# A change to a kernel

A Trainium2 kernel in raw Bass. Each change is traced through the code before it is run; then its result is given, and at the end why.

## The inputs

From the reference program:

~~~python
D_MODEL = 1024
BATCH = 1
SEQ = 256
DEPTH = 2
ATTN_HEADS = 8
HEAD_DIM = 64
ATTN_WIDTH = ATTN_HEADS * HEAD_DIM
CONV_GROUPS = 8
CONV_WIDTH = D_MODEL - ATTN_WIDTH
CONV_KERNEL = 31
MIX_IN = 3 * ATTN_WIDTH + 2 * CONV_WIDTH
ROPE_THETA = 10000.0
MOBA_BLOCK = 256
MOBA_TOPK = 3
MOBA_Q_CHUNK = 32
PEER_HEADS = 8
PEER_NKEYS = 128
PEER_EXPERTS = PEER_NKEYS * PEER_NKEYS
PEER_QDIM = 256
PEER_HALF = PEER_QDIM // 2
PEER_TOPK = 16
PEER_TOK_CHUNK = 128
DEEPNORM_ALPHA = (2 * DEPTH) ** 0.25
DEEPNORM_BETA = (8 * DEPTH) ** -0.25
LN_EPS = 1e-5
kernel_name = "hymba_moba_conformer_peer_deepnorm"
_drawn_inputs = setup_inputs
def setup_inputs(seed: int = 0) -> dict:
    key = jax.random.key(seed)
    ks = jax.random.split(key, 16)
    f32 = jnp.float32
    x = jax.random.normal(ks[0], (BATCH, SEQ, D_MODEL), f32)
    col_scale = jnp.concatenate([
        jnp.ones((2 * ATTN_WIDTH,), f32),
        jnp.full((ATTN_WIDTH,), DEEPNORM_BETA, f32),
        jnp.ones((2 * CONV_WIDTH,), f32)])
    w_in = jax.random.normal(ks[1], (DEPTH, D_MODEL, MIX_IN), f32) * D_MODEL ** -0.5 * col_scale
    conv_w = jax.random.normal(ks[2], (DEPTH, CONV_KERNEL, CONV_WIDTH), f32) * CONV_KERNEL ** -0.5
    conv_b = 0.01 * jax.random.normal(ks[3], (DEPTH, CONV_WIDTH), f32)
    conv_ln_g = 1.0 + 0.01 * jax.random.normal(ks[4], (DEPTH, CONV_WIDTH), f32)
    conv_ln_b = 0.01 * jax.random.normal(ks[5], (DEPTH, CONV_WIDTH), f32)
    w_out = jax.random.normal(ks[6], (DEPTH, D_MODEL, D_MODEL), f32) * D_MODEL ** -0.5 * DEEPNORM_BETA
    ln1_g = 1.0 + 0.01 * jax.random.normal(ks[7], (DEPTH, D_MODEL), f32)
    ln1_b = 0.01 * jax.random.normal(ks[8], (DEPTH, D_MODEL), f32)
    peer_wq = jax.random.normal(ks[9], (DEPTH, D_MODEL, PEER_HEADS * PEER_QDIM), f32) * D_MODEL ** -0.5
    peer_keys = jax.random.normal(ks[10], (DEPTH, PEER_HEADS, 2, PEER_NKEYS, PEER_HALF), f32) * PEER_HALF ** -0.5
    peer_u = jax.random.normal(ks[11], (DEPTH, PEER_EXPERTS, D_MODEL), f32) * D_MODEL ** -0.5
    peer_v = jax.random.normal(ks[12], (DEPTH, PEER_EXPERTS, D_MODEL), f32) * DEEPNORM_BETA
    ln2_g = 1.0 + 0.01 * jax.random.normal(ks[13], (DEPTH, D_MODEL), f32)
    ln2_b = 0.01 * jax.random.normal(ks[14], (DEPTH, D_MODEL), f32)
    return {"x": x, "w_in": w_in, "conv_w": conv_w, "conv_b": conv_b,
            "conv_ln_g": conv_ln_g, "conv_ln_b": conv_ln_b, "w_out": w_out,
            "ln1_g": ln1_g, "ln1_b": ln1_b, "peer_wq": peer_wq, "peer_keys": peer_keys,
            "peer_u": peer_u, "peer_v": peer_v, "ln2_g": ln2_g, "ln2_b": ln2_b}
def setup_inputs(seed=0):
    import zlib
    import numpy as np
    out = dict(_drawn_inputs(seed))
    spreads = {}
    factors = {'conv_b': 2.841, 'conv_ln_g': 3.419, 'conv_ln_b': 3.476}
    for name, (base, spread) in spreads.items():
        noise = np.random.default_rng([zlib.crc32(name.encode()), seed]).standard_normal(out[name].shape)
        drawn = base * np.exp(spread * noise) if base else spread * noise
        out[name] = __import__('jax').numpy.asarray(drawn.astype(out[name].dtype))
    for name, factor in factors.items():
        out[name] = (out[name] * factor).astype(out[name].dtype)
    return out
~~~

## The kernel

This version passes the check below. Parts that the changes do not touch are left out, as marked.

~~~python
from contextlib import ExitStack
import numpy as np
import concourse.bass as bass
from concourse import mybir
P = 128
SEQ, D, DEPTH = 256, 1024, 2
HEADS, DH = 8, 64
AW = HEADS * DH
CW = D - AW
TAPS = 31
PH, NK, TOPK = 8, 128, 16
HC = 2 * PH
# ... lines 13 to 18 left out
KC = D // P
CT = CW // P
PAIRS = HEADS // 2
HALF = D // 2
AG0 = 0
# ... lines 24 to 28 left out
TILES = V0 + NK
# ... lines 30 to 32 left out
RAW_RING, UNIT_SLOTS, UNIT_SEMS = 8, 8, 4
EARLY = 4
# ... lines 35 to 39 left out
HI_LEAD, LO_LEAD = 3, 2
WHI_LEAD, WLO_LEAD = 2, 1
GROUP = 8
GROUPS = SEQ // GROUP
# ... lines 44 to 61 stand in the diff
TOP_GROUPS = 4
SUM_BEHIND = 4
AT_START, AT_NORM = (20, 4), (0, 44)
AHEAD_CLOCK, AT_NORM_AHEAD = (5, 26), (0, 0)
# ... lines 66 to 78 left out
V_RAW_GROUPS, V_SLOTS = 3, 4
# ... lines 80 to 83 left out
GATE_UNIT = 2.0 ** 15
SEG = NK // 2
WIDE, NARROW = 4, 4
# ... lines 87 to 93 stand in the diff
        self.per_layer, self.unit, self.primed = per_layer, unit, primed
        self.one = (self.sem, unit)
    def __call__(self, layer, k):
        return self.sem, (layer * self.per_layer + k + self.primed) * self.unit
class Steps:
    def __init__(self, engine, sem, base, per_turn):
        self.engine, self.sem, self.per_turn = engine, sem, per_turn
# ... lines 101 to 105 left out
    def settle(self, n=None):
        self.engine.wait_ge(self.sem, self.base + (self.n if n is None else n))
# ... lines 108 to 115 left out
def build(nc, x_in, stream, keys_t, conv_p, ln_p, rope, causal, x1_dram, out):
# ... lines 117 to 122 left out
    with ctx:
        start = (nc.sbuf_base + 31) // 32 * 32
        used = [start]
        def place(name, shape, dt=f32, at=None):
            size = int(np.prod(shape[1:])) * (2 if dt in (bf16, f16) else 4)
            if at is None:
                at = used[0]
# ... lines 130 to 180 left out
        def inside(name, at, shape, dt=f32):
            assert at + int(np.prod(shape[1:])) * 4 <= NK * SEQ * 4
            return place(name, shape, dt, at=act + at)
# ... lines 184 to 186 left out
        conv_sb = inside("conv_sb", 18944, [P, CT, TAPS + 3])
        u_pad = inside("u_pad", 19968, [P, CT, WINDOW])
        acc = inside("conv_acc", 24576, [P, CT, SEQ])
        xc = inside("conv_centred", 28672, [P, CT, SEQ])
        sq = inside("conv_squares", 32768, [P, CT, SEQ])
        sg = inside("sigmoid", 36864, [P, CT, SEQ])
        chunk_sums = inside("chunk_sums", 36864, [P, 2, SEQ])
        rstd = inside("conv_rstd", 40960, [P, 2, SEQ])
        q_sb = inside("q_rotated", 43008, [P, TT, AW])
        k_sb = inside("k_rotated", 47104, [P, TT, AW])
        m1, m2 = inside("rope_cos_part", 51200, [P, AW]), inside("rope_sin_part", 53248, [P, AW])
# ... lines 198 to 211 stand in the diff
        ln_spare = inside("ln_squares_unused", 86016, [P, D])
        v_raw = inside("v_raw", 8192, [P, V_RAW, D])
        v_sum = inside("v_sums", 8192 + V_RAW * D * 4, [P, TT, D])
# ... lines 215 to 247 left out
        strip_sum, strip_part = piece(STRIP), piece(STRIP)
        bank = [ctx.enter_context(nc.psum_tensor(f"bank{n}", [P, 512], f32)) for n in range(8)]
# ... lines 250 to 252 left out
        conv_banks = {1: bank[5], 2: bank[7], 3: bank[6]}
# ... lines 254 to 256 left out
        def signal(name, per_layer, unit=1, primed=0):
            return Signal(ctx, nc, name, per_layer, unit, primed)
# ... lines 259 to 280 left out
        tile_used = signal("tile_used", TILES, primed=RING)
# ... lines 282 to 288 left out
        conv_in = signal("conv_params_in", 1, 16)
# ... lines 290 to 292 left out
        sig_done, conv_u = signal("sigmoid_done", CT), signal("conv_u", CT)
# ... lines 294 to 301 left out
        mix_conv_hi, mix_conv = signal("mixed_conv_hi", CT), signal("mixed_conv", CT)
# ... lines 303 to 306 left out
        std_done, normed = signal("conv_std_done", 1), signal("conv_normed", CT)
        silu_done = signal("silu_done", CT)
# ... lines 309 to 311 left out
        x1_kept, x1_back = signal("x1_in_dram", TT, 16), signal("x1_back", TT, 16)
        u_kept = [signal(f"u_in_dram{n}", 1, 16) for n in range(SHIFTED)]
        shifted_in = [signal(f"shifted_u_in{n}", SHIFTS, 16) for n in range(SHIFTED)]
# ... lines 315 to 321 stand in the diff
        chosen, chosen_ps = signal("chosen", 1), signal("chosen_t_ps", TT)
        tables = signal("chosen_tables", TT)
        gelu_done = signal("gelu_done", NK, primed=RING)
# ... lines 325 to 334 left out
        def whole_number(column):
# ... lines 336 to 338 left out
        def raw_unit(q):
            first = 2 * q if 2 * q < EARLY else (2 * q - EARLY) % RAW_RING
# ... lines 341 to 348 left out
        def v_accs(g):
            first = 0 if g % 2 else 4
# ... lines 351 to 364 left out
        def _(sp):
# ... lines 366 to 374 left out
            turns = TILES // RING
            attn, conv = WO0 // RING, WO0 // RING + 1
            for layer in range(DEPTH):
                first = layer * turns
                if layer:
# ... lines 380 to 389 stand in the diff
                with sp.Fori(first + 1, first + attn) as turn:
                    for j in range(RING):
                        load(turn, turn, j)
                def load_half(f):
                    sp.dma_start(raw_of(f), stream[ds((layer * TILES + WQ0 + f) * P, P), :])\
                      .then_inc(*unit_loads(f // 2).one)
                for j in range(RING):
                    load(first + attn, first + conv, j)
                sp.wait_ge(*normed(layer, CT))
# ... lines 399 to 401 left out
                for j in range(RING):
                    load(first + conv, first + attn, j)
                for f in range(EARLY, HALF_TILES):
# ... lines 405 to 408 left out
                    elif f < EARLY + RAW_RING:
                        sp.wait_ge(*tile_used(layer, n - 3 * RING + 1))
# ... lines 411 to 447 left out
        def _(pool):
# ... lines 449 to 459 left out
            def diagonal(s):
                return ident[:, s * STRIP:(s + 1) * STRIP]
            pool.wait_ge(*consts_made(0, 1))
            nc.gpsimd.tensor_tensor(strip_sum[:, :], diagonal(0), diagonal(1), ALU.add)\
              .then_inc(*strips_summed.one)
            pool.wait_ge(*strips_summed(0, 1))
            nc.gpsimd.tensor_tensor(strip_part[:, :], strip_sum[:, :], diagonal(2), ALU.add)\
              .then_inc(*strips_summed.one)
            pool.wait_ge(*strips_summed(0, 2))
            nc.gpsimd.tensor_tensor(strip_sum[:, :], strip_part[:, :], diagonal(3), ALU.add)\
              .then_inc(*strips_summed.one)
            for layer in range(DEPTH):
                def unit_to_half(q):
                    slot = slice(q % UNIT_SLOTS, q % UNIT_SLOTS + 1)
                    pool.wait_ge(*bound_made(layer, q + 1))
# ... lines 475 to 480 stand in the diff
                                        ALU.add, ALU.max).then_inc(*w_made.one)
                nc.gpsimd.tensor_scalar(x_peak[:, 2:3], x_peak[:, 0:1], LN_REACH, x_peak[:, 1:2],
                                        ALU.mult, ALU.add).then_inc(*x_unit.one)
# ... lines 484 to 487 left out
                nc.gpsimd.tensor_scalar(whole_number(x_peak[:, 5:6]), whole_number(x_peak[:, 4:5]),
                                        -1.0, float(268 << 23), ALU.mult, ALU.add)\
                  .then_inc(*x_unit.one)
                nc.gpsimd.tensor_scalar(x_peak[:, 6:7], x_peak[:, 4:5], 2.0 ** -15, None,
                                        ALU.mult).then_inc(*x_unit.one)
                pool.wait_ge(*x_unit(layer, 4))
                nc.gpsimd.tensor_scalar(x_peak[:, 7:8], whole_number(x_peak[:, 6:7]),
                                        float(-63 << 23), None, ALU.add).then_inc(*x_unit.one)
                pool.wait_ge(*x_unit(layer, 5))
                for q in range(UNITS):
# ... lines 498 to 500 left out
                    nc.gpsimd.tensor_scalar(whole_number(from_half[:, slot]),
                                            whole_number(bound[:, slot]), x_peak[:, 7:8], None,
                                            ALU.add).then_inc(*back_made.one)
                pool.wait_ge(*reach_made(layer, 1))
                nc.gpsimd.tensor_scalar(w_unit[:, 3:4], whole_number(w_unit[:, 1:2]), -1.0,
                                        float(309 << 23), ALU.mult, ALU.add).then_inc(*w_made.one)
                pool.wait_ge(*u_top(layer, 1))
                pool.wait_ge(*w_made(layer, 2))
                nc.gpsimd.tensor_scalar(w_unit[:, 4:5], whole_number(w_unit[:, 2:3]), -1.0,
                                        w_unit[:, 3:4], ALU.mult, ALU.add).then_inc(*w_made.one)
# ... lines 511 to 515 left out
                nc.gpsimd.tensor_scalar(w_unit[:, 6:7], w_unit[:, 5:6], 1.0 / GATE_UNIT, None,
                                        ALU.mult).then_inc(*w_made.one)
# ... lines 518 to 530 left out
                def v_scale(g):
# ... lines 532 to 538 left out
                    nc.gpsimd.tensor_scalar(whole_number(v_back[:, v_slot(g)]),
                                            whole_number(v_bound[:, v_slot(g)]), w_unit[:, 7:8],
                                            None, ALU.add).then_inc(*v_back_made.one)
# ... lines 542 to 554 left out
        def _(act):
# ... lines 556 to 558 left out
            for layer in range(DEPTH):
                def head(turn, j, following=False):
# ... lines 561 to 567 left out
                    act.wait_ge(*tile_used(layer, RING * turn + (j - RING + 1)))
                    nc.scalar.activation(hi[:, j, :], raw[:, j, :], ACT.Copy).then_inc(*hi_done.one)
                def slot_of(f):
                    return slice(f // 2 % UNIT_SLOTS, f // 2 % UNIT_SLOTS + 1)
                def half_head(f):
                    n = WQ0 + f
                    act.wait_ge(*unit_made(layer, f // 2 + 1))
                    act.wait_ge(*tile_used(layer, n - RING + 1 if f else WO0))
                    nc.scalar.activation(half_parts(n)[:, 0, :], raw_of(f), ACT.Copy,
                                         scale=to_half[:, slot_of(f)]).then_inc(*hi_done.one)
# ... lines 578 to 589 left out
                def x_head(layer, done, t, c):
# ... lines 591 to 593 left out
                    if done:
                        act.wait_ge(*x_unit(layer, 4))
                        nc.scalar.activation(xt_half[:, here[0], here[1], here[2]], src, ACT.Copy,
                                             scale=x_peak[:, 5:6]).then_inc(*xt_hi.one)
# ... lines 598 to 600 left out
                def root(which, t):
                    act.wait_ge(*ln_meaned(layer, TT * which + t + 1))
                    nc.scalar.activation(ln_spare[:, :], res[:, t, :], ACT.Square,
                                         bias=ln_mean[:, t:t + 1],
# ... lines 605 to 607 left out
                    nc.scalar.activation(ln_std[:, t:t + 1], ln_squares[:, t:t + 1], ACT.Sqrt,
                                         scale=1.0 / D, bias=eps[:, :]).then_inc(*ln_root.one)
                if layer == 0:
                    act.wait_ge(*eps_made(0, 1))
                if layer == 0:
                    head(0, AG0)
# ... lines 614 to 617 left out
                for n in range(AG0 + (2 if layer else 1), AG0 + HI_LEAD):
                    head(0, n)
                def qk_transposed(c):
                    act.wait_ge(*qk_ps(layer, c + 1))
                    pairs = slice(2 * (c % 2), 2 * (c % 2) + 2)
                    src = acc_banks[c][:, :].rearrange("p (k t) -> p k t", k=2)
                    nc.scalar.activation((q_t, k_t)[c // 2][:, pairs, :], src, ACT.Copy)\
                      .then_inc(*qk_done.one)
# ... lines 626 to 633 stand in the diff
                    for s in range(SHIFTS):
                        act.dma_start(shifted[n][s * STRIP:(s + 1) * STRIP, :, 0:REACH[n]],
# ... lines 636 to 641 stand in the diff
                    if (n - AG0) % 2:
# ... lines 643 to 668 stand in the diff
                        qk_transposed(1)
                def sums_from_ps(which):
                    act.wait_ge(*sums_ps(layer, which + 1))
                    nc.scalar.activation(chunk_sums[:, which, :],
                                         sums_bank[:, which * SEQ:(which + 1) * SEQ], ACT.Copy)\
# ... lines 674 to 676 left out
                act.dma_start(ln1_g[:, :], ln_p[ds(layer * 4, 1), :].to_broadcast([P, D]))\
                   .then_inc(*ln1_in.one)
                act.dma_start(ln1_b[:, :], ln_p[ds(layer * 4 + 1, 1), :].to_broadcast([P, D]))\
# ... lines 680 to 688 left out
                def exps(g):
                    act.wait_ge(*max_done(layer, g + 1))
                    slot = g % PROBS_RING
                    for t, (c0, c1) in enumerate(((0, P), (P, 3 * P))):
                        nc.scalar.activation(pr[:, slot, c0:c1], score_banks[g % 2][:, c0:c1],
                                             ACT.Exp, scale=SCALE,
                                             bias=neg_max[:, 2 * g + t:2 * g + t + 1],
# ... lines 696 to 713 left out
                for c in range(CT):
                    act.wait_ge(*normed(layer, c + 1))
                    nc.scalar.activation(sq[:, c, :], xc[:, c, :], ACT.Silu,
                                         bias=conv_sb[:, c, TAPS + 2:TAPS + 3],
                                         scale=conv_sb[:, c, TAPS + 1:TAPS + 2])\
# ... lines 719 to 723 left out
                act.wait_ge(*tile_used(layer, WO0))
# ... lines 725 to 770 left out
                def score_group(c):
                    for t in range(TT):
                        act.wait_ge(*sp_ps(layer, TT * c + t + 1))
                        at = (t * HC + c * TOP_GROUPS) * NK
# ... lines 775 to 777 left out
                def query_out(n):
                    act.wait_ge(*tile_used(layer, n + 1))
# ... lines 780 to 802 left out
                def gelu(b):
                    f = U0 - WQ0 + b
                    act.wait_ge(*tile_used(layer, U0 + b + 1))
                    act.wait_ge(*back_made(layer, f // 2 + 1))
                    nc.scalar.activation(h[:, b * SEQ:(b + 1) * SEQ],
                                         ring_banks[b % RING][:, 0:SEQ], ACT.Gelu,
                                         scale=from_half[:, slot_of(f)]).then_inc(*gelu_done.one)
# ... lines 810 to 849 left out
                def w_head(i, j):
                    i, j = i + j // RING, j % RING
                    act.wait_ge(*tile_used(layer, RING * i + (V0 + j - RING + 1)))
                    nc.scalar.activation(ws[:, j, 0, :], h[:, ds(i * (RING * SEQ) + j * SEQ, SEQ)],
                                         ACT.Copy).then_inc(*whi_done.one)
                def first_w_heads():
                    act.wait_ge(*w_done(layer, GROUPS))
                    act.wait_ge(*squared(layer, UNITS))
                    for b in range(WHI_LEAD):
                        nc.scalar.activation(ws[:, b, 0, :], h[:, b * SEQ:(b + 1) * SEQ],
                                             ACT.Copy).then_inc(*whi_done.one)
# ... lines 861 to 865 left out
                def half_v_head(m):
                    n, g, slot = v_place(m)
                    act.wait_ge(*v_made(layer, g + 1))
                    act.wait_ge(*tile_used(layer, n - RING + 1))
                    nc.scalar.activation(half_w[:, slot, 0, :], v_raw_of(m), ACT.Copy,
                                         scale=v_to_half[:, v_slot(g)]).then_inc(*hi_done.one)
                def half_w_head(b):
                    act.wait_ge(*tile_used(layer, V0 + b - RING + 1))
                    nc.scalar.activation(w_half[:, b % RING, 0, :], h[:, b * SEQ:(b + 1) * SEQ],
                                         ACT.Copy).then_inc(*whi_done.one)
                def v_square(g, pair):
# ... lines 877 to 883 left out
                    first = RING * (g % V_RAW_GROUPS) + 2 * pair
                    column = 2 * (g % 2) + pair
# ... lines 886 to 932 left out
        def _(dve):
# ... lines 934 to 946 left out
            for layer in range(DEPTH):
# ... lines 948 to 973 left out
                def half_v_rest(m):
                    n, g, slot = v_place(m)
                    dve.wait_ge(*hi_done(layer, n + 1))
                    vec.scalar_tensor_tensor(half_w[:, slot, 1, :], v_raw_of(m),
                                             v_to_half[:, v_slot(g)], half_w[:, slot, 0, :],
                                             ALU.mult, ALU.subtract).then_inc(*lo_done[slot].one)
# ... lines 980 to 988 left out
                def v_sums_out(g, t):
                    done = 2 * TT * (g + 1)
                    if t == 0:
                        dve.wait_ge(*tile_used(layer, V0 + V_TILES + RING * (g + 1)))
# ... lines 993 to 1000 left out
                    for c in range(2):
# ... lines 1002 to 1004 left out
                        else:
                            vec.scalar_tensor_tensor(here, src, v_back[:, v_slot(g)], here,
                                                     ALU.mult, ALU.add).then_inc(*v_out.one)
                def add_x(t, before):
                    dve.wait_ge(*x1_back(layer, TT))
                    dve.wait_ge(*v_out(layer, before))
                    vec.scalar_tensor_tensor(v_sum[:, t, :], x[:, t, :], ALPHA, v_sum[:, t, :],
                                             ALU.mult, ALU.add).then_inc(*x_added.one)
# ... lines 1013 to 1030 left out
                def layer_norm(which, gain, shift, last):
# ... lines 1032 to 1043 left out
                    def centred_gain(t):
                        step.settle()
                        vec.tensor_scalar(ln_mean[:, t:t + 1], ln_sum[:, 2 * t:2 * t + 1],
                                          ln_sum[:, 2 * t + 1:2 * t + 2], -1.0 / D,
                                          ALU.add, ALU.mult).then_inc(*ln_meaned.one)
# ... lines 1049 to 1053 left out
                    def scaled_shift(t):
# ... lines 1055 to 1057 left out
                        for cols in halves:
                            vec.scalar_tensor_tensor(
                                x[:, t, cols], x[:, t, cols], ln_rstd[:, t:t + 1],
                                shift[:, cols], ALU.mult, ALU.add).then_inc(*last.one)
# ... lines 1062 to 1068 left out
                    dve.wait_ge(*tile_used(layer, (WQ0, TILES)[which]))
# ... lines 1070 to 1072 left out
                if layer == 0:
                    rest(0, AG0)
                    x_rests(0)
                    for t in range(TT):
                        dve.wait_ge(*x_loaded[t](0, 1))
                        dve.sem_inc(*x_ready.one)
                        dve.sem_inc(*x_ready.one)
                else:
# ... lines 1081 to 1105 stand in the diff
                            dve.wait_ge(*rotated(layer, before + t))
                        src = banks[t][:, :].rearrange("p (h a d) -> p h a d", a=2, d=DH // 2)
                        cos = rope_sb[:, t, 0, :][:, None, :].to_broadcast([P, HEADS, DH])
                        sin = rope_sb[:, t, 1, :].rearrange("p (a d) -> p a d", a=2)
                        m2v = m2[:, :].rearrange("p (h a d) -> p h a d", a=2, d=DH // 2)
                        step(vec.tensor_tensor(m1[:, :].rearrange("p (h d) -> p h d", d=DH),
                                               banks[t][:, :].rearrange("p (h d) -> p h d", d=DH),
                                               cos, ALU.mult))
                        for a in range(2):
                            step(vec.tensor_tensor(
                                m2v[:, :, a, :], src[:, :, 1 - a, :],
                                sin[:, a, :][:, None, :].to_broadcast([P, HEADS, DH // 2]),
                                ALU.mult))
# ... lines 1119 to 1149 stand in the diff
                                               ag_banks[c][0][:, 0:SEQ], sg[:, c, :], ALU.mult))
# ... lines 1151 to 1165 stand in the diff
                step.settle()
                dve.sem_inc(*acc_done.one)
                def row_maxima(g):
                    dve.wait_ge(*sc_ps(layer, g + 1))
                    for t, (c0, c1) in enumerate(((0, P), (P, 3 * P))):
                        step(vec.reduce_max(row_max[:, 2 * g + t:2 * g + t + 1],
                                            score_banks[g % 2][:, c0:c1], X))
                    step.settle()
                    vec.tensor_scalar(neg_max[:, 2 * g:2 * g + 2], row_max[:, 2 * g:2 * g + 2],
                                      -SCALE, None, ALU.mult).then_inc(*max_done.one)
# ... lines 1176 to 1196 left out
                dve.wait_ge(*tile_used(layer, QKV0 + KC))
                rotate(bank[2:4], k_sb, TT, (0,))
                dve.wait_ge(*mean_ps(layer, 1))
                vec.scalar_tensor_tensor(
                    xc[:, :, :], total_bank[:, None, 0:SEQ].to_broadcast([P, CT, SEQ]),
                    -float(TOTALS), acc[:, :, :], ALU.mult, ALU.add).then_inc(*centred.one)
# ... lines 1203 to 1294 left out
                for i in range(PH // PAIR_HEADS):
                    for e in range(PAIR_HEADS):
                        g0 = 2 * (PAIR_HEADS * i + e)
                        sums = comb[:, TT * e:TT * e + TT, :]
                        for cols, a0, n_a, n_b in ((slice(0, WIDE_SUMS), 0, WIDE, TOPK),
                                                   (slice(WIDE_SUMS, SUMS), WIDE, TOPK - WIDE,
                                                    NARROW)):
                            first = top_v[:, :, g0, a0:a0 + n_a]
                            second = top_v[:, :, g0 + 1, 0:n_b]
                            shape = [P, TT, n_a, n_b]
# ... lines 1305 to 1420 left out
                def one_hots(seg, i, k, slot=0):
                    one_hot = gate_slots[seg][slot][0]
                    tok = ds(i * (TURN_GROUPS * GROUP) + k * GROUP, GROUP)
                    shape = [P, GROUP, 3, SEG // 2, 2]
# ... lines 1425 to 1430 left out
                def gated(seg, i, k, slot=0):
                    one_hot, gated_a = gate_slots[seg][slot]
                    dve.wait_ge(*hot_done(layer, seg * GROUPS + TURN_GROUPS * i + (k + 1)))
                    vec.tensor_tensor(
# ... lines 1435 to 1440 left out
                        ALU.mult).then_inc(*gated_done.one)
                def gate_block(seg, i, k):
# ... lines 1443 to 1446 left out
                    scale = w_unit[:, 6:7] if seg else 1.0 / GATE_UNIT
# ... lines 1448 to 1524 left out
        def _(pe):
            mm = nc.tensor.matmul
            for _ in range(RING):
                pe.sem_inc(tile_used.sem, 1)
# ... lines 1529 to 1531 left out
            for layer in range(DEPTH):
# ... lines 1533 to 1544 left out
                def weight(part, slot, k):
# ... lines 1546 to 1551 left out
                def unit_sum(first, turn=0):
                    pe.wait_ge(*squared(layer, 2 * turn + (first + 1)))
                    if first > 2:
                        pe.wait_ge(*bound_made(layer, 2 * turn + first))
# ... lines 1556 to 1558 left out
                def tile_by_x(slot, dst, weight=weight, xt=xt, between=None):
# ... lines 1560 to 1566 left out
                    last.then_inc(*tile_used.one)
                def half_tile(slot, dst, between=None):
                    tile_by_x(slot, dst, half_weight, xt_half, between)
                def first_by_x(n0, dsts, done, ready, clock_products, weight=weight, xt=xt,
# ... lines 1571 to 1599 left out
                    for c in range(2):
                        pe.wait_ge(*xt_lo(layer, done + 2 + c + 1))
                        for n, dst in tiles:
# ... lines 1603 to 1606 left out
                            if ends:
                                last.then_inc(*tile_used.one)
                    for n, dst in tiles[1:] if between else tiles:
                        low_by_high(n, dst, True).then_inc(*tile_used.one)
                def tokens_by_tile(t, slot, stationary, chunks, banks, first, final):
                    for n, (k, col, c) in enumerate(chunks):
                        dst, cols = banks[c][:, :], slice(col, col + HALF)
                        begin = first and n < len(banks)
                        end = final and n >= len(chunks) - len(banks)
# ... lines 1616 to 1620 left out
                def by_tile(slot, stationary, chunks, banks, first, final):
                    for t in range(TT):
                        last = tokens_by_tile(t, slot, stationary, chunks, banks[t], first, final)
                    last.then_inc(*tile_used.one)
                def half_tokens(t, slot, columns, banks, first, final):
                    tok = slice(t * P, (t + 1) * P)
                    for c in columns:
                        dst, cols = banks[c][:, :], slice(c * HALF, (c + 1) * HALF)
# ... lines 1629 to 1635 left out
                def last_tiles(wait, stationary=None, behind_second=None):
# ... lines 1637 to 1650 left out
                    for c in range(2):
                        for j in range(RING):
                            last = piece_of(1, j, halves[c:c + 1])
                            if c == 1:
                                last.then_inc(*tile_used.one)
# ... lines 1656 to 1675 left out
                first_by_x(AG0, [ag_banks[0][e][:, 0:SEQ] for e in range(early)], 0, x_of_last,
                           AT_NORM if layer else AT_START)
                for n in range(AG0 + early, QKV0):
                    pe.wait_ge(*lo_done[n % RING](layer, n // RING + 1))
                    tile_by_x(n % RING, ag_banks[(n - AG0) // 2][(n - AG0) % 2][:, 0:SEQ])
# ... lines 1681 to 1687 stand in the diff
                                      shifted[n][:, b, SHIFTS * k:SHIFTS * k + SEQ],
                                      start=k == 0, stop=k == TAP_STEPS[n] - 1)
                    last.then_inc(*conv_ps.one)
                def qkv_half(n, t):
# ... lines 1692 to 1697 left out
                    if t == TT - 1:
                        last.then_inc(*tile_used.one)
# ... lines 1700 to 1712 left out
                for m in range(KC):
                    if m % 4 == 0:
                        pe.wait_ge(*conv_u(layer, m // 4 + 1))
                    qkv_tile(QKV0 + m)
                    if m == 1:
                        pe.wait_ge(*conv_u(layer, CT))
# ... lines 1719 to 1746 left out
                def weighted_values(pair):
                    if pair:
                        pe.wait_ge(*mix_lo(layer, pair))
                    for e in range(2):
                        g = 2 * pair + e
                        pe.wait_ge(*pt_done(layer, g + 1))
                        rows, cols = slice(DH * e, DH * e + DH), slice(g * DH, (g + 1) * DH)
# ... lines 1754 to 1758 left out
                def conv_project(c, t):
                    n = WO0 + c
                    pe.wait_ge(*mix_conv(layer, c + 1))
                    pe.wait_ge(*lo_done[n % RING](layer, n // RING + 1))
                    last = tokens_by_tile(t, n % RING, mixed_part,
                                          [(PAIRS + c, 0, 0), (PAIRS + c, HALF, 1)],
# ... lines 1765 to 1771 stand in the diff
                total_of_chunks(0, mean_ps)
                qkv_half(WO0 - 4, 1)
                qkv_half(WO0 - 3, 0)
# ... lines 1775 to 1841 left out
                def gate_matrices(seg, i, k, slot=0):
# ... lines 1843 to 1845 left out
                    for t in range(GROUP):
                        dst = (acc_banks, ring_banks)[seg][k % 2][:, t * SEG:(t + 1) * SEG]
# ... lines 1848 to 1899 left out
                def v_sum_of(g):
# ... lines 1901 to 1905 left out
                    column = 2 * (g % 2)
# ... lines 1907 to 1909 left out
                def half_v_turn(g):
                    for j in range(RING):
# ... lines 1912 to 1915 left out
                        last.then_inc(*tile_used.one)
# ... lines 1917 to 1937 left out
    both = np.stack([np.concatenate([cos, cos], 1), np.concatenate([-sin, sin], 1)], 1)
# ... lines 1939 to 1973 left out
~~~

## The check

Each version is built for the chip and then run in the instruction-level simulator with its race detector on. The run must end, and the outputs must be finite and agree with the reference within bounds. A version can fail by a data race, a semaphore race, a deadlock, NaN or inf, wrong values, a read of memory that it has not written, or a refusal by the build. The simulator fills memory that was never written with NaN and refuses most reads of bytes that still belong to an earlier tile.

## Change 1, to the kernel above

~~~diff
--- before.py
+++ after.py
@@ -44,18 +44,29 @@
 GROUP_TILES = NK // 2 // GROUPS
 TURN_GROUPS = RING // GROUP_TILES
 TABLE_BLOCKS = 6
-SHIFTS, SHIFTED = 4, 3
+SHIFTS = 4
+STRIP_CHUNKS = (1, 3)
+SHIFTED = len(STRIP_CHUNKS)
 STRIP = P // SHIFTS
 WINDOW = 288
-TAP_STEPS = (2, 8, 8)
+TAP_STEPS = (2, 8)
 assert SHIFTS * TAP_STEPS[-1] == TAPS + 1
 PE_SHARE = SHIFTS * TAP_STEPS[0]
 REACH = [SHIFTS * (steps - 1) + SEQ for steps in TAP_STEPS]
 assert max(REACH) + SHIFTS - 1 <= WINDOW
 PER_CHUNK = TAPS + 3
 TOTALS = CW // STRIP
-DVE_TAPS = ((0, 0, 4, 3, 4, 4, 4, 3), (4, 6, 4, 6, 2, 0, 6, 4))
-assert sum(map(sum, DVE_TAPS)) == 2 * TAPS - PE_SHARE
+TAP_COLUMNS = 3 * PER_CHUNK - SHIFTS
+PARTS_OF_TAPS = {0: (1, 25), 2: (1, 22)}
+DVE_TAPS = ((0, 0, 4, 3, 4, 4, 4, 4), (4, 4, 3, 3, 2, 4, 2, 0))
+assert sum(map(sum, DVE_TAPS)) == sum(end - first for first, end in PARTS_OF_TAPS.values())
+POOL_TAPS = {0: (25, TAPS), 1: (PE_SHARE, TAPS), 2: (22, TAPS)}
+ADDED = (0,) * 5 + (1,) * 6 + (1, 2) * 8 + (1,) * 8
+ADDED_TAP = [POOL_TAPS[c][0] + 1 + ADDED[:n].count(c) for n, c in enumerate(ADDED)]
+assert all(ADDED.count(c) == end - first - 1 for c, (first, end) in POOL_TAPS.items())
+ACT_TAPS = ((0, 0, 2, 3, 3, 3, 3, 3), (4, 4, 4, 4, 2, 0, 0, 0))
+assert sum(map(sum, ACT_TAPS)) == len(ADDED)
+PRODUCTS = 8
 PROBS_RING = 4
 TURNS = NK // RING
 LAST = TURNS - 1
@@ -87,7 +98,7 @@
 WIDE_SUMS = WIDE * TOPK
 SUMS = WIDE_SUMS + (TOPK - WIDE) * NARROW
 assert (WIDE + 1) * (NARROW + 1) > TOPK
-DVE_STEPS = 431
+DVE_STEPS = 421
 class Signal:
     def __init__(self, ctx, nc, name, per_layer, unit=1, primed=0):
         self.sem = ctx.enter_context(nc.semaphore(name))
@@ -198,14 +209,15 @@
         v_sb = inside("v", 55296, [P, TT, AW])
         q_t = inside("q_t", 59392, [P, PAIRS, SEQ])
         k_t = inside("k_t", 63488, [P, PAIRS, SEQ])
-        four_taps = inside("four_taps_of_strips", 68608, [P, SHIFTS, SHIFTED * PER_CHUNK - SHIFTS])
+        four_taps = inside("four_taps_of_strips", 68608, [P, SHIFTS, TAP_COLUMNS])
         tri_f = inside("causal_f", 67584, [P, P])
         pr = inside("probs", 73728, [P, PROBS_RING, 3 * P])
         p_t = inside("probs_t", 79872, [P, PROBS_RING, 3 * P])
         shifted = [inside(f"shifted_u{n}", at, [P, SHIFTS, WINDOW])
-                   for n, at in enumerate((73728, 86016, 90624))]
+                   for n, at in enumerate((73728, 86016))]
         spread = [inside(f"spread_taps{n}", at, [P, SHIFTS, TAP_STEPS[n], STRIP])
-                  for n, at in enumerate((79872, 95232, 99328))]
+                  for n, at in enumerate((79872, 99328))]
+        products = inside("tap_products", 90624, [P, PRODUCTS, SEQ])
         mixed = inside("mixed", 104320, [P, KC, 2, SEQ], f32r)
         res = inside("residual", 120832, [P, TT, D])
         early_raw = inside("early_raw", 36864, [P, EARLY, D])
@@ -315,7 +327,10 @@
         four_taps_in = signal("four_taps_in", SHIFTS, 16)
         strips_summed = signal("strip_sums", SHIFTS - 1)
         spread_made, conv_ps = signal("spread_taps_made", SHIFTED), signal("conv_ps", SHIFTED)
-        conv_out = signal("conv_ps_out", 2)
+        conv_out = signal("conv_ps_out", 1)
+        pads_made, past_cleared = signal("u_pads_made", 2), signal("past_taps_cleared", 1)
+        tap_begun = signal("tap_sums_begun", 5)
+        product_made, tap_added = signal("tap_product_made", len(ADDED)), signal("tap_added", len(ADDED))
         qp_done, sp_ps = signal("peer_q_done", HC), signal("peer_scores_ps", TT * 4)
         s_done = signal("peer_scores_done", TT * 4)
         best_done, gate_exp = signal("best_done", 1), signal("gate_exp", 1)
@@ -380,10 +395,10 @@
                     sp.wait_ge(*tile_used(layer - 1, TILES))
                 sp.dma_start(conv_sb[:, :, :], conv_p[ds(layer * P, P), :]).then_inc(*conv_in.one)
                 for s in range(SHIFTS):
-                    column = (CT - SHIFTED) * PER_CHUNK + s
+                    column = PER_CHUNK + s
                     sp.dma_start(four_taps[s * STRIP:(s + 1) * STRIP, :, :],
                                  conv_p[ds(layer * P, P),
-                                        column:column + SHIFTED * PER_CHUNK - SHIFTS]
+                                        column:column + TAP_COLUMNS]
                                  .rearrange("(b c) n -> c b n", c=STRIP))\
                       .then_inc(*four_taps_in.one)
                 sp.dma_start(rope_sb[:, :, :, :], rope).then_inc(*rope_in.one)
@@ -475,6 +490,39 @@
                     nc.gpsimd.tensor_scalar(whole_number(to_half[:, slot]),
                                             whole_number(bound[:, slot]), -1.0, float(191 << 23),
                                             ALU.mult, ALU.add).then_inc(*unit_made.one)
+                def spread_taps(n):
+                    first = (STRIP_CHUNKS[n] - 1) * PER_CHUNK
+                    taps_of = slice(first, first + SHIFTS * (TAP_STEPS[n] - 1) + 1, SHIFTS)
+                    shape = [P, SHIFTS, TAP_STEPS[n], STRIP]
+                    nc.gpsimd.tensor_tensor(
+                        spread[n][:, :, :, :],
+                        four_taps[:, :, taps_of][:, :, :, None].to_broadcast(shape),
+                        strip_sum[:, None, None, :].to_broadcast(shape), ALU.mult)\
+                      .then_inc(*spread_made.one)
+                if layer:
+                    pool.wait_ge(*tile_used(layer - 1, TILES))
+                nc.gpsimd.memset(u_pad[:, :, 0:TAPS - 1], 0.0).then_inc(*pads_made.one)
+                nc.gpsimd.memset(u_pad[:, :, TAPS - 1 + SEQ:WINDOW], 0.0).then_inc(*pads_made.one)
+                pool.wait_ge(*four_taps_in(layer, SHIFTS))
+                pool.wait_ge(*pads_made(layer, 2))
+                past = slice(PER_CHUNK + TAPS - SHIFTS + 1, TAP_COLUMNS, PER_CHUNK)
+                nc.gpsimd.memset(four_taps[(SHIFTS - 1) * STRIP:, :, past], 0.0)\
+                  .then_inc(*past_cleared.one)
+                pool.wait_ge(*past_cleared(layer, 1))
+                pool.wait_ge(*strips_summed(0, SHIFTS - 1))
+                for n in range(SHIFTED):
+                    spread_taps(n)
+                last_added = {}
+                for n, c in enumerate(ADDED):
+                    total = (xc, acc, xc)[c][:, c, :]
+                    if c in last_added:
+                        pool.wait_ge(*tap_added(layer, last_added[c] + 1))
+                    else:
+                        pool.wait_ge(*tap_begun(layer, (2, 3, 5)[c]))
+                    pool.wait_ge(*product_made(layer, n + 1))
+                    nc.gpsimd.tensor_tensor(total, total, products[:, n % PRODUCTS, :], ALU.add)\
+                      .then_inc(*tap_added.one)
+                    last_added[c] = n
                 unit_to_half(0)
                 pool.wait_ge(*peaks_found(layer, 2))
                 nc.gpsimd.tensor_scalar(w_unit[:, 0:1], x_peak[:, 0:1], x_peak[:, 1:2], LEAST,
@@ -626,8 +674,9 @@
                 def kept_columns(n, s=0, width=WINDOW):
                     return x1_dram[0:P, n * WINDOW + s:n * WINDOW + s + width]
                 def keep_u(n):
-                    act.wait_ge(*conv_u(layer, CT - SHIFTED + n + 1))
-                    act.dma_start(kept_columns(n), u_pad[:, CT - SHIFTED + n, :])\
+                    c = STRIP_CHUNKS[n]
+                    act.wait_ge(*conv_u(layer, c + 1))
+                    act.dma_start(kept_columns(n), u_pad[:, c, :])\
                        .then_inc(*u_kept[n].one)
                 def load_shifted(n):
                     act.wait_ge(*u_kept[n](layer, 1))
@@ -636,6 +685,24 @@
                                       kept_columns(n, s, REACH[n])
                                       .rearrange("(b c) t -> c b t", c=STRIP))\
                            .then_inc(*shifted_in[n].one)
+                def begin_sum(dst, c, n):
+                    nc.scalar.activation(dst[:, c, :], u_pad[:, c, n:n + SEQ], ACT.Identity,
+                                         scale=conv_sb[:, c, n:n + 1],
+                                         bias=conv_sb[:, c, TAPS:TAPS + 1])\
+                      .then_inc(*tap_begun.one)
+                def begin_part(dst, c, n):
+                    nc.scalar.activation(dst[:, c, :], u_pad[:, c, n:n + SEQ], ACT.Copy,
+                                         scale=conv_sb[:, c, n:n + 1]).then_inc(*tap_begun.one)
+                multiplied = [0]
+                def tap_products(count):
+                    for i in range(multiplied[0], multiplied[0] + count):
+                        c, n = ADDED[i], ADDED_TAP[i]
+                        if i >= PRODUCTS:
+                            act.wait_ge(*tap_added(layer, i - PRODUCTS + 1))
+                        nc.scalar.activation(products[:, i % PRODUCTS, :], u_pad[:, c, n:n + SEQ],
+                                             ACT.Copy, scale=conv_sb[:, c, n:n + 1])\
+                          .then_inc(*product_made.one)
+                    multiplied[0] += count
                 for n in range(AG0, QKV0):
                     head(0, n + HI_LEAD)
                     c = (n - AG0) // 2
@@ -643,26 +710,35 @@
                         act.wait_ge(*tile_used(layer, n + 1))
                         nc.scalar.activation(sg[:, c, :], ag_banks[c][1][:, 0:SEQ],
                                              ACT.Sigmoid).then_inc(*sig_done.one)
+                    if n == AG0 + 2:
+                        act.wait_ge(*conv_in(layer, 1))
+                        act.wait_ge(*pads_made(layer, 2))
+                        act.wait_ge(*conv_u(layer, 1))
+                        begin_sum(acc, 0, 0)
+                        begin_part(xc, 0, POOL_TAPS[0][0])
                     if n == AG0 + 4:
                         keep_u(0)
+                        begin_sum(acc, 1, POOL_TAPS[1][0])
                     if n == AG0 + 5:
                         load_shifted(0)
                     if n == AG0 + 6:
-                        keep_u(1)
+                        act.wait_ge(*conv_u(layer, 3))
+                        begin_sum(acc, 2, 0)
+                        begin_part(xc, 2, POOL_TAPS[2][0])
+                    tap_products(ACT_TAPS[0][n - AG0])
                 def conv_from_ps(c):
-                    act.wait_ge(*conv_ps(layer, c))
+                    act.wait_ge(*conv_ps(layer, SHIFTED))
                     nc.scalar.activation(acc[:, c, :], conv_banks[c][:, 0:SEQ], ACT.Identity,
                                          scale=1.0, bias=conv_sb[:, c, TAPS:TAPS + 1])\
                       .then_inc(*conv_out.one)
                 for m in range(KC):
                     head(0, QKV0 + m + HI_LEAD)
                     if m == 0:
-                        keep_u(2)
+                        keep_u(1)
+                    if m == 2:
                         load_shifted(1)
-                    if m == 2:
-                        load_shifted(2)
+                    tap_products(ACT_TAPS[1][m])
                     if m == CONV_BEHIND + 1:
-                        conv_from_ps(2)
                         conv_from_ps(3)
                     if m == KC - 1:
                         qk_transposed(0)
@@ -1081,25 +1157,27 @@
                     x_rests(0)
                     rest(0, AG0)
                 rest(0, AG0 + 1)
-                step(vec.memset(u_pad[:, :, 0:TAPS - 1], 0.0))
-                step(vec.memset(u_pad[:, :, TAPS - 1 + SEQ:WINDOW], 0.0))
-                tap, tap_step, tapped = [0, PE_SHARE], [0, 0], [0]
+                tap = {c: first for c, (first, _) in PARTS_OF_TAPS.items()}
+                tap_step, tapped = {}, [0]
                 def taps(count, chunks):
                     for _ in range(count):
-                        left = [(TAPS - tap[c], c) for c in range(chunks) if tap[c] < TAPS]
+                        left = [(PARTS_OF_TAPS[c][1] - tap[c], c) for c in chunks
+                                if tap[c] < PARTS_OF_TAPS[c][1]]
                         other = [pair for pair in left if pair[1] != tapped[0]]
                         c = max(other or left)[1]
                         n = tap[c]
                         window, weight = u_pad[:, c, n:n + SEQ], conv_sb[:, c, n:n + 1]
-                        if n == (0, PE_SHARE)[c]:
-                            tap_step[c] = step(vec.tensor_scalar(
-                                acc[:, c, :], window, weight, conv_sb[:, c, TAPS:TAPS + 1],
-                                ALU.mult, ALU.add))
+                        if c in tap_step:
+                            step.settle(tap_step[c])
                         else:
-                            step.settle(tap_step[c])
-                            tap_step[c] = step(vec.scalar_tensor_tensor(
-                                acc[:, c, :], window, weight, acc[:, c, :], ALU.mult, ALU.add))
+                            dve.wait_ge(*tap_begun(layer, (1, 3, 4)[c]))
+                        tap_step[c] = step(vec.scalar_tensor_tensor(
+                            acc[:, c, :], window, weight, acc[:, c, :], ALU.mult, ALU.add))
                         tap[c], tapped[0] = n + 1, c
+                def add_part(c):
+                    dve.wait_ge(*tap_added(layer, len(ADDED) - ADDED[::-1].index(c)))
+                    step.settle(tap_step[c])
+                    step(vec.tensor_tensor(acc[:, c, :], acc[:, c, :], xc[:, c, :], ALU.add))
                 def rotate(banks, dst, before, tokens=range(TT)):
                     for t in tokens:
                         if before + t:
@@ -1119,31 +1197,13 @@
                         step.settle()
                         vec.tensor_tensor(dst[:, t, :], m1[:, :], m2[:, :], ALU.add)\
                            .then_inc(*rotated.one)
-                def spread_taps():
-                    dve.wait_ge(*four_taps_in(layer, SHIFTS))
-                    dve.wait_ge(*strips_summed(0, SHIFTS - 1))
-                    past = slice(PER_CHUNK + TAPS - SHIFTS + 1, SHIFTED * PER_CHUNK - SHIFTS,
-                                 PER_CHUNK)
-                    step(vec.memset(four_taps[(SHIFTS - 1) * STRIP:, :, past], 0.0))
-                    step.settle()
-                    for n, count in enumerate(TAP_STEPS):
-                        first = n * PER_CHUNK
-                        taps_of = slice(first, first + SHIFTS * (count - 1) + 1, SHIFTS)
-                        shape = [P, SHIFTS, count, STRIP]
-                        vec.tensor_tensor(
-                            spread[n][:, :, :, :],
-                            four_taps[:, :, taps_of][:, :, :, None].to_broadcast(shape),
-                            strip_sum[:, None, None, :].to_broadcast(shape), ALU.mult)\
-                           .then_inc(*spread_made.one)
                 for m, count in enumerate(DVE_TAPS[0]):
                     rest(0, AG0 + m + LO_LEAD)
-                    if m == 1:
-                        spread_taps()
                     if m == 2:
                         dve.wait_ge(*conv_in(layer, 1))
                     c = m // 2
                     if c < CT - 1:
-                        taps(count, max(1, min(m // 2, 2)))
+                        taps(count, (0,))
                     if m % 2:
                         dve.wait_ge(*sig_done(layer, c + 1))
                         step(vec.tensor_tensor(u_pad[:, c, TAPS - 1:TAPS - 1 + SEQ],
@@ -1151,15 +1211,18 @@
                         step.settle()
                         dve.sem_inc(*conv_u.one)
                     if c == CT - 1:
-                        taps(count, 2)
+                        taps(count, (0, 2))
                 for m, count in enumerate(DVE_TAPS[1]):
                     rest(0, QKV0 + m + LO_LEAD)
-                    taps(count, 2)
+                    taps(count, (0, 2))
+                    if m == KC - 2:
+                        add_part(0)
+                        add_part(2)
                     if m == 5:
                         dve.wait_ge(*rope_in(layer, 1))
                         dve.wait_ge(*tile_used(layer, QKV0 + 4))
                         rotate(bank[0:2], q_sb, 0)
-                step.settle(tap_step[1])
+                dve.wait_ge(*tap_added(layer, len(ADDED)))
                 dve.wait_ge(*conv_ps(layer, 1))
                 step(vec.tensor_tensor(acc[:, 1, :], conv_banks[1][:, 0:SEQ], acc[:, 1, :],
                                        ALU.add))
@@ -1681,7 +1744,7 @@
                 def conv_chunk(n):
                     pe.wait_ge(*spread_made(layer, n + 1))
                     pe.wait_ge(*shifted_in[n](layer, SHIFTS))
-                    dst = conv_banks[CT - SHIFTED + n]
+                    dst = conv_banks[STRIP_CHUNKS[n]]
                     for k in range(TAP_STEPS[n]):
                         for b in range(SHIFTS):
                             last = mm(dst[b * STRIP:(b + 1) * STRIP, 0:SEQ], spread[n][:, b, k, :],
@@ -1765,7 +1828,7 @@
                                           model_banks[t], c == 0, False)
                     if t == TT - 1:
                         last.then_inc(*tile_used.one)
-                pe.wait_ge(*conv_out(layer, 2))
+                pe.wait_ge(*conv_out(layer, 1))
                 pe.wait_ge(*acc_done(layer, 1))
                 sums_of_chunks(0, acc)
                 qkv_half(WO0 - 4, 0)
~~~

### Trace

1. Hunks in order.
- Constants: `STRIP_CHUNKS = (1, 3)`, `SHIFTED` 2, `TAP_STEPS = (2, 8)`, tap tables, `PRODUCTS = 8`.
- `DVE_STEPS` 431 to 421.
- Places: one `shifted` and one `spread` dropped, `spread[1]` moved to 99328, `products` added at 90624.
- Signals: `conv_out` down to 1; `pads_made`, `past_cleared`, `tap_begun`, `product_made`, `tap_added` added.
- SP: `four_taps` source column.
- Pool: pad memsets, past-tap memset, spread products, 35 adds into `xc`/`acc`.
- ScalarE: `begin_sum`, `begin_part`, `tap_products`, keep/load points, `conv_from_ps(3)` only.
- VectorE: memsets and spread removed, taps on chunks 0 and 2, `add_part`.
- PE: `conv_banks[STRIP_CHUNKS[n]]`, `conv_out(layer, 1)`.

2. Tap tables. VectorE parts: 24 + 21 = 45; `DVE_TAPS` rows give 23 + 22 = 45. `ADDED`: 5 zeros, 6 + 8 + 8 = 22 ones, 8 twos, 35 in all; needed 5, 22 and 8. `ACT_TAPS`: 17 + 18 = 35. Coverage: chunk 0 has tap 0, 1..24, 25, 26..30. Chunk 1 has PE 0..7, then 8, 9..30. Chunk 2 has 0, 1..21, 22, 23..30. Chunk 3 is all PE. The bias enters once per chunk, through `begin_sum` or `conv_from_ps(3)`. All 31 taps appear exactly once.

3. Spread columns. `TAP_COLUMNS` is 3*34 - 4 = 98, the old width. The source starts at `PER_CHUNK + s`; s = 3 ends at 135 of 136. For n = 1, `first` is 68 and the slice is 68..96 by 4, eight columns. `past` is 62 and 96 on partitions 96..127; 96 is tap 31 of chunk 3, which must be zero. Values agree.

4. Does `DVE_STEPS` still match? Gone: two pad memsets, one past memset, 54 taps, 57 steps. New: 45 taps plus two `add_part`, 47. The difference is 10, and 431 - 10 = 421.

5. Bytes. `shifted[0]` 73728..78336, `spread[0]` 79872..80896, `shifted[1]` 86016..90624, `products` 8*256*4 = 8192 to 98816, `spread[1]` 99328..103424, `mixed` from 104320. Nothing printed overlaps `products`; `ln_spare` ends at 90112. `xc` lies at 28672..32768 and is otherwise idle until `centred`.

6. Could layer 1 overwrite layer 0's tail through these aliases? Pool has `pool.wait_ge(*tile_used(layer - 1, TILES))` before the pads, and SP has that same wait before `conv_sb` and `four_taps`. ScalarE reaches its first write to `acc`, `xc` or `products` only after `pads_made(layer, 2)`, so it inherits that order. `tile_used` at `TILES` follows every V product, hence the `h` and `v_raw` reads that fed them.

7. Pads. VectorE used to write them itself. Now ScalarE waits `pads_made(layer, 2)` at n = 2 before its first read and before `keep_u`. VectorE reads windows after `tap_begun`, whose increments follow that wait. Its gated write covers columns 30..285, disjoint from 0..29 and 286..287. Ordered.

8. Pool-to-Pool dependencies. The Trainium skill's GPSIMD page warns that consecutive Pool instructions are not a barrier between cores. The past memset follows `four_taps_in` and is waited through `past_cleared` before spreading; `strip_sum` through `strips_summed`. Every later add waits `tap_added(layer, last_added[c] + 1)` for the same total. Alternating adds 11 (chunk 1) and 12 (chunk 2) write different rows. All operands are SBUF fp32, so Pool may take them.

9. First adds: `(2, 3, 5)[c]`. ScalarE issues acc0, xc0 (n = 2), acc1 (n = 4), acc2, xc2 (n = 6), so begun values 2, 3 and 5 are xc0, acc1 and xc2. VectorE's `(1, 3, 4)[c]` gives acc0 = 1 and acc2 = 4. Both match; ScalarE's queue is strict FIFO.

10. Product ring. Trip n = 2 makes products 0 and 1, n = 3 makes 2..4, n = 4 makes 5..7. n = 5 makes 8..10 and waits `tap_added` 1..3; slot 0 is rewritten only after add 0 read it. Middle trip n = 6: 11..13, with 12 the first chunk 2 product, after `conv_u(layer, 3)`. Chunk 1 products begin at n = 4, after `keep_u(0)` waits `conv_u` 2. Last, product 34 at QKV m = 4 waits `tap_added` 27.

11. Is there a cycle among ScalarE, VectorE and Pool? ScalarE at n = 2 needs `conv_u` 1, which VectorE gives at m = 1 after the sigmoid of n = 1 and `rest(3)`, whose head was issued at n = 0. At n = 4, `conv_u` 2 needs the sigmoid of n = 3, issued earlier. At n = 6, `conv_u` 3 needs the n = 5 sigmoid, issued before that turn's product waits. VectorE at m = 6 needs `tap_begun` 4; ScalarE reaches it after `head(9)`, needing only tiles up to 5. Add 12 needs begun 5, issued before product 12. Pool waits on no later VectorE work within its adds. No cycle.

12. `add_part`. For chunk 0 the last index is 4, so `tap_added` 5; for chunk 2 it is 26, so 27. ScalarE makes product 26 at QKV m = 2, well before VectorE needs it at m = 6; its own `head(QKV0 + 5)` needs tiles no later than QKV0 + 1. The taps run before `add_part` and m = 7 has count 0, so `tap_step[c]` is final and is settled.

13. Final sums. VectorE waits `tap_added` 35 before adding bank 5 into `acc[:, 1]`, replacing the settle of the old chunk 1 step. The following `step.settle()` covers the two part additions before `acc_done`. Chunk 3 is covered by `conv_out(layer, 1)`. The later `xc` overwrite follows `mean_ps`, behind those sums.

14. Removed signals. `conv_from_ps(3)` waits `conv_ps(layer, SHIFTED)` = 2, the last PE conv group, so the later reuse of `shifted` and `spread` by `pr` and `p_t` stays behind it. The calls of `conv_chunk` are in lines left out; so is the total of semaphores, which grows by three (five added, two dropped). `load_shifted(1)` stands at m = 2, where the last load stood before.

15. Operands. `ACT.Copy` with a `[P, 1]` scale and `Identity` with pointer scale and bias fit ScalarE's affine form. The four-dimensional Pool multiply has three free dims, with broadcasts as inputs, over SBUF.

16. Forecast: no fault stands on the printed lines. The riskiest new access is Pool's read-modify-write of `xc`/`acc` from the `products` ring, closed by `tap_begun`, `product_made`, Pool's own wait `tap_added(layer, last_added[c] + 1)` and the reuse wait `tap_added(layer, i - PRODUCTS + 1)`. The remaining doubt is the unprinted `conv_chunk` calls. The version should pass.

Verdict before the run: it passes the check (chance of passing: 84 in 100).

### Result

The version passed the check.

## Why change 1 passed

A near version failed with a data race:

~~~text
RaceCondition: Serialization hazard (Pool instruction with Q7 core 6 writing SBUF partitions 96-111 then Pool instruction with Q7 core 0 writing SBUF partitions 96-111): the earlier instruction is Pool instruction #16 and engine Pool is only synchronized with Pool instructions through #13 when the current instruction issues; two Q7 cores both reading, or both writing, the same 16 SBUF partitions at the same time can corrupt data and hang the Pool engine (seen on trn2 hardware). Make the Pool engine wait for the earlier instruction's completion before it issues the current one.
Earlier instruction:
[cut]
~~~

From that version to this one:

~~~diff
--- before.py
+++ after.py
@@ -505,4 +505,5 @@
                 nc.gpsimd.memset(u_pad[:, :, TAPS - 1 + SEQ:WINDOW], 0.0).then_inc(*pads_made.one)
                 pool.wait_ge(*four_taps_in(layer, SHIFTS))
+                pool.wait_ge(*pads_made(layer, 2))
                 past = slice(PER_CHUNK + TAPS - SHIFTS + 1, TAP_COLUMNS, PER_CHUNK)
                 nc.gpsimd.memset(four_taps[(SHIFTS - 1) * STRIP:, :, past], 0.0)\
~~~

The delicate place is the Pool memset of the past taps. It writes `four_taps[(SHIFTS - 1) * STRIP:, :, past]`, that is, partitions 96 to 127. Just before it stand two memsets of `u_pad` on all 128 partitions. The cores are counted from an operand's start partition: in a memset from partition 0, core 6 serves 96-111, while in the one from 96 core 0 does. The bytes differ, yet two cores would write the same 16 partitions at once.

The rule comes from the message: two Q7 cores both reading, or both writing, the same 16 SBUF partitions at the same time can corrupt data and hang the engine. The Trainium skill adds that consecutive Pool instructions are no barrier between cores.

`pool.wait_ge(*pads_made(layer, 2))` stands before the memset, so both pad memsets are complete when it issues. The near version lacks only that line; `four_taps_in` there orders DMAs, not Pool work. Its message names core 6 then core 0 on 96-111, with instruction #16 beyond the synchronized #13; counted on from the second strip sum, the last Pool instruction that Pool had waited for, #16 is a pad memset. On the other side, `past_cleared` holds the full-width spread products until the memset ends.

On a chip. No chip run of this version is shown, and a pass in the simulator leaves that open.

The trace in hindsight. The forecast was right, but the trace reached it without closing the place where the near version breaks. Step 8 cites the warning about Pool instructions and then treats the past memset only through `four_taps_in` and `past_cleared`; the wait on `pads_made` before it goes unmentioned, as does the shift of cores when an operand starts at partition 96. Step 16 therefore ranks the product ring as riskiest.

The tap counts, byte ranges, ring waits and the `DVE_STEPS` difference recount as written. Step 14 left the `conv_chunk` calls and the semaphore total open; the pass settles both for the check. The tile bounds of steps 11 and 12 rest on a `RING` value that is not printed.

